# A change to a kernel

A Trainium2 kernel in raw Bass. Each change is traced through the code before it is run; then its result is given, and at the end why.

## The inputs

From the reference program:

~~~python
D_MODEL = 2048
BATCH = 1
SEQ = 256
DEPTH = 2
N_A_LAYERS = DEPTH // 2
N_B_LAYERS = DEPTH - N_A_LAYERS
EPS = 1e-6
GLA_HEADS = 4
GLA_DK = D_MODEL // 2
GLA_DV = D_MODEL
GLA_HK = GLA_DK // GLA_HEADS
GLA_HV = GLA_DV // GLA_HEADS
GLA_GATE_RANK = 16
GLA_GATE_TAU = 16.0
GLA_CHUNK = 64
GLA_IN = 2 * GLA_DK + 2 * GLA_DV + GLA_GATE_RANK
DIFF_HEAD_DIM = 128
DIFF_HEADS = D_MODEL // (2 * DIFF_HEAD_DIM)
DIFF_VDIM = 2 * DIFF_HEAD_DIM
DIFF_QK = DIFF_HEADS * 2 * DIFF_HEAD_DIM
DIFF_V = DIFF_HEADS * DIFF_VDIM
Q_BLOCK = 128
D_FF = -(-8 * D_MODEL // (3 * 256)) * 256
kernel_name = "yoco_gla_diffattn_hybrid"
_drawn_inputs = setup_inputs
def setup_inputs(seed: int = 0) -> dict:
    key = jax.random.key(seed)
    ks = jax.random.split(key, 24)
    f32 = jnp.float32
    def w(k, shape, fan_in):
        return jax.random.normal(k, shape, f32) * (fan_in ** -0.5)
    def gain(k, shape):
        return 1.0 + 0.02 * jax.random.normal(k, shape, f32)
    return {
        "x": jax.random.normal(ks[0], (BATCH, SEQ, D_MODEL), f32),
        "gla_attn_norm": gain(ks[1], (N_A_LAYERS, D_MODEL)),
        "gla_w_in": w(ks[2], (N_A_LAYERS, D_MODEL, GLA_IN), D_MODEL),
        "gla_w_alpha2": w(ks[3], (N_A_LAYERS, GLA_GATE_RANK, GLA_DK), GLA_GATE_RANK),
        "gla_b_alpha": 0.1 * jax.random.normal(ks[4], (N_A_LAYERS, GLA_DK), f32),
        "gla_head_norm": gain(ks[5], (N_A_LAYERS, GLA_HV)),
        "gla_w_out": w(ks[6], (N_A_LAYERS, GLA_DV, D_MODEL), GLA_DV),
        "kv_norm": gain(ks[7], (D_MODEL,)),
        "w_kv": w(ks[8], (D_MODEL, DIFF_QK + DIFF_V), D_MODEL),
        "k_norm": gain(ks[9], (DIFF_HEAD_DIM,)),
        "diff_attn_norm": gain(ks[10], (N_B_LAYERS, D_MODEL)),
        "diff_w_q": w(ks[11], (N_B_LAYERS, D_MODEL, DIFF_QK), D_MODEL),
        "diff_q_norm": gain(ks[12], (N_B_LAYERS, DIFF_HEAD_DIM)),
        "diff_lambda_q1": 0.1 * jax.random.normal(ks[13], (N_B_LAYERS, DIFF_HEAD_DIM), f32),
        "diff_lambda_k1": 0.1 * jax.random.normal(ks[14], (N_B_LAYERS, DIFF_HEAD_DIM), f32),
        "diff_lambda_q2": 0.1 * jax.random.normal(ks[15], (N_B_LAYERS, DIFF_HEAD_DIM), f32),
        "diff_lambda_k2": 0.1 * jax.random.normal(ks[16], (N_B_LAYERS, DIFF_HEAD_DIM), f32),
        "diff_head_norm": gain(ks[17], (N_B_LAYERS, DIFF_VDIM)),
        "diff_w_out": w(ks[18], (N_B_LAYERS, DIFF_V, D_MODEL), DIFF_V),
        "ffn_norm": gain(ks[19], (DEPTH, D_MODEL)),
        "ffn_w_in": w(ks[20], (DEPTH, D_MODEL, 2 * D_FF), D_MODEL),
        "ffn_w_out": w(ks[21], (DEPTH, D_FF, D_MODEL), D_FF),
    }
def setup_inputs(seed=0):
    import zlib
    import numpy as np
    out = dict(_drawn_inputs(seed))
    spreads = {}
    factors = {'gla_head_norm': 3.921,
     'kv_norm': 4.338,
     'k_norm': 5.731,
     'diff_attn_norm': 6.477,
     'diff_q_norm': 6.87,
     'diff_lambda_q1': 64.0,
     'diff_lambda_k1': 30.572,
     'diff_head_norm': 29.309,
     'ffn_norm': 2.838}
    for name, (base, spread) in spreads.items():
        noise = np.random.default_rng([zlib.crc32(name.encode()), seed]).standard_normal(out[name].shape)
        drawn = base * np.exp(spread * noise) if base else spread * noise
        out[name] = __import__('jax').numpy.asarray(drawn.astype(out[name].dtype))
    for name, factor in factors.items():
        out[name] = (out[name] * factor).astype(out[name].dtype)
    return out
~~~

## The kernel

This version passes the check below. Parts that the changes do not touch are left out, as marked.

~~~python
import math
from contextlib import ExitStack
import numpy as np
import concourse.bass as bass
from concourse import mybir
F32 = mybir.dt.float32
F32R = mybir.dt.float32r
U32 = mybir.dt.uint32
ACT = mybir.ActivationFunctionType
ALU = mybir.AluOpType
AX_X = mybir.AxisListType.X
P = 128
D = 2048
S = 256
TB = S // P
CB = 512
KT = D // P
EPS = 1e-6
H_G, DK, DV, RANK, CHUNK = 4, D // 2, D, 16, 64
HK, HV = DK // H_G, DV // H_G
# ... lines 21 to 26 left out
PAIRS = F // CB
# ... lines 28 to 31 left out
UNIT_KT = 2
SLOTS = 4
UB = KT // UNIT_KT
UBF = FKT // UNIT_KT
G_BLOCKS, O_BLOCKS, FI_BLOCKS, D_BLOCKS = 12, D // CB, 2 * PAIRS, 12
# ... lines 37 to 44 left out
def transpose_jobs():
# ... lines 46 to 48 left out
    for n, (name, j, is_split) in enumerate(order):
# ... lines 50 to 54 left out
def turn_jobs():
# ... lines 56 to 60 left out
    units["gla_o", 3] = UNIT0["gla_out"] + 2
    for n in range(4):
        units["gla_x", n] = UNIT0["gla_out"] + block_length("gla_out", n, UB) + 1
    for n in range(3):
        units["ffn0_x", n] = UNIT0["ffn_out0"] + UBF * (n + 1) + 1
    for n in range(4):
# ... lines 67 to 73 stand in the diff
        units["diff_x", n] = UNIT0["diff_out"] + block_length("diff_out", n, UB) + 1
    taken = {job: unit + 8 for job, unit in units.items()}
    for name in ("gla_x", "diff_x"):
        for n in range(1, 4):
            taken[name, n] = taken[name, n - 1] + 6
    return units, taken
# ... lines 80 to 86 left out
TURN = {job: n for n, job in enumerate(TURN_UNIT)}
TURN_SPLIT = {job: n for n, job in enumerate(job for job in TURN_UNIT if job[0] not in ("gla_qk", "diff_k", "diff_q"))}
XQ_SPOT = [(2, 6), (3, 6), (0, 5), (0, 7)]
XQ_ORDER = [2, 3, 0, 1]
GAIN = {"attn": 0, "ffn0": KT, "kv": 2 * KT, "diff": 3 * KT, "ffn1": 4 * KT, "gla_head": 5 * KT}
# ... lines 92 to 95 left out
GAIN_ROWS = GAIN["b_alpha"] + FT
# ... lines 97 to 102 left out
C_IDENT, C_DIST, C_MASK, C_KEEP = 0, P, P + S, 2 * P + S
C_COLS = C_KEEP + S
E_FROM, E_INVERSE, E_END, E_ACROSS, E_SECOND = 0, S, 2 * S, 2 * S + TB * CHUNK, 3 * S + TB * CHUNK - P
def constants():
# ... lines 107 to 109 left out
    out = np.zeros((P, C_COLS), np.float32)
    out[:, C_IDENT:C_IDENT + P] = i == c
# ... lines 112 to 116 left out
def trunk(nc, x_in, attn_norm, gla_w_in, w_alpha2, b_alpha, gla_head_norm, gla_w_out, kv_norm, w_kv, k_norm,
          diff_norm, diff_w_q, q_norm, lq1, lk1, lq2, lk2, diff_head_norm, diff_w_out, ffn_norm, ffn_w_in,
          ffn_w_out, const_in, out):
    with ExitStack() as ctx:
        def sb(name, shape, dt=F32, stack=ctx):
            return stack.enter_context(nc.sbuf_tensor(name, shape, dt))
        def sem(name):
            return ctx.enter_context(nc.semaphore(name))
# ... lines 125 to 131 left out
        xT = sb("xT", [P, 2, KT, S], F32R)
        raw = sb("raw", [P, SLOTS, UNIT_KT, CB])
        w_hi = sb("w_hi", [P, SLOTS, UNIT_KT, CB], F32R)
        w_lo = sb("w_lo", [P, SLOTS, UNIT_KT, CB], F32R)
        tok = sb("tok", [P, TB, CB])
        scratch = sb("scratch", [P, TB * CB])
        junk = sb("junk", [P, CB])
        const = sb("const", [P, C_MASK])
        gain_rows = sb("gain_rows", [GAIN_ROWS, P])
# ... lines 141 to 160 left out
        with ExitStack() as s1:
            tables = sb("tables", [P, C_COLS - C_MASK], F32, s1)
            g_at = sb("g_at", [P, H_G, 3, P], F32, s1)
            g_r = sb("g_r", [P, TB, DV], F32, s1)
            g_v = sb("g_v", [P, 2, TB, HV], F32, s1)
            a_raw = sb("a_raw", [P, KT, RANK], F32, s1)
            a_w = sb("a_w", [P, KT, GATE_ROWS], F32R, s1)
# ... lines 168 to 185 left out
            g_oT = sb("g_oT", [P, 2, KT, S], F32R, s1)
        with ExitStack() as s1:
            place("gap_h", 0, s1)
            hT = sb("hT", [P, 2, FKT, S], F32R, s1)
            x_turned = sb("x_turned", [P, 2, TB, CB], F32, s1)
        with ExitStack() as s1:
# ... lines 192 to 194 left out
            d_v = sb("d_v", [P, 2, TB, CB], F32, s1)
            probs = sb("probs", [P, 2, 3 * P], F32, s1)
            place("gap_d", 0, s1)
            with ExitStack() as s2:
                xT_q = sb("xT_q", [P, 2, KT, S], F32R, s2)
            d_oT = sb("d_oT", [P, 2, KT, S], F32R, s1)
            q_squares = sb("q_squares", [P, TB * CB], F32, s1)
            p_squares = sb("p_squares", [P, 6 * P], F32, s1)
            p_turned = sb("p_turned", [P, 6 * P], F32, s1)
        acc = [[ctx.enter_context(nc.psum_tensor(f"acc{p}{tb}", [P, CB], F32)) for tb in range(TB)] for p in range(2)]
        tps = [ctx.enter_context(nc.psum_tensor(f"tps{b}", [P, CB], F32)) for b in range(2)]
        side = [ctx.enter_context(nc.psum_tensor(f"side{b}", [P, CB], F32)) for b in range(2)]
        a_parts = a_w[:, :, :].rearrange("p k (n r) -> p k n r", n=3)
        ident = const[:, C_IDENT:C_IDENT + P]
        mask = tables[:, 0:P].bitcast(U32)
        dist = const[:, C_DIST:C_DIST + S]
        raw_in = [sem(f"raw_in{s}") for s in range(SLOTS)]
        hi_done = sem("hi_done")
        lo_done = sem("lo_done")
        unit_used = sem("unit_used")
        evacuated = [sem(f"evacuated{p}") for p in range(2)]
        t_done = [sem(f"t_done{b}") for b in range(2)]
# ... lines 217 to 222 stand in the diff
        gains_in = sem("gains_in")
        gains_t = sem("gains_t")
        gains_ready = sem("gains_ready")
        gate_in = sem("gate_in")
        small_in = sem("small_in")
        x_sq_done = sem("x_sq_done")
# ... lines 229 to 233 left out
        cleared = sem("cleared")
# ... lines 235 to 291 left out
        r_in = leaving(g_r[:, 0, 0:TB * CB])
# ... lines 293 to 297 left out
        q_in = leaving(d_q[:, 0:TB * CB // S, :].rearrange("q a n -> q (a n)"))
# ... lines 299 to 301 left out
        def turn_buffers(name, n):
# ... lines 303 to 308 left out
            if name == "diff_o" and n < 2:
# ... lines 310 to 312 left out
            if name == "diff_o" and n >= 2:
# ... lines 314 to 322 left out
        def turned(tb, at=squares_at):
# ... lines 324 to 326 left out
        def tile_of(dst, part, kt):
            return dst[:, part, kt, :].rearrange("q (b s t) -> q b s t", b=TB, t=SQ)
        def hidden(part, n, tb):
            return hT[:, part, bass.ds(4 * n, 4), tb * P:(tb + 1) * P].rearrange("q k (s t) -> q k s t", t=SQ)
        block = ctx.enter_context(nc.Block())
        @block.sync
        def _(sp):
# ... lines 334 to 342 stand in the diff
                                  ("diff_head", diff_head_norm[0]), ("b_alpha", b_alpha[0])):
                    load_gain(name, vec, gains_in)
                sp.dma_start(const[:, C_DIST:], const_in[:, C_DIST:C_MASK]).then_inc(tables_in, 16)
                sp.dma_start(tables[:, :], const_in[:, C_MASK:]).then_inc(tables_in, 16)
            def load(slot, u, src, rounds):
                if not isinstance(u, int) or u >= SLOTS:
                    sp.wait_ge(lo_done, u + 1 - SLOTS)
                sp.dma_start(raw[:, slot, :, :], src).then_inc(raw_in[slot], 16)
            all_moves = [(g, s) for g in range(P // SQ) for s in range(P // SQ)]
            def move_squares(layer, n, at):
                moves = all_moves[MOVES_BESIDE * (at - MOVE_UNIT):][:MOVES_BESIDE] if at >= MOVE_UNIT else []
                if at == MOVE_UNIT:
                    sp.wait_ge(h_squares, TB * PAIRS * layer + TB * (n + 1))
                for g, s in moves:
                    sp.dma_start(squares_at[g * SQ:(g + 1) * SQ, s], squares_in[s * SQ:(s + 1) * SQ, g]).then_inc(h_moved, 16)
            def move_probs(n, k):
                if k == 0:
                    sp.wait_ge(p_squared, n + 1)
                    if n:
                        sp.wait_ge(p_out, 2 * n)
                for g, s in all_moves[MOVES_BESIDE * k:][:MOVES_BESIDE]:
                    sp.dma_start(p_at[g * SQ:(g + 1) * SQ, s], p_in[s * SQ:(s + 1) * SQ, g]).then_inc(p_moved, 16)
            def load_block(phase, b, w, col, units=UB):
                rows = w.rearrange("(u j p) n -> u p j n", j=UNIT_KT, p=P)
                for k in range(units):
                    u = UNIT0[phase] + b * units + k
                    if phase.startswith("ffn_out") and b == 0:
                        move_squares(int(phase[-1]), PAIRS - 1, k)
# ... lines 371 to 378 stand in the diff
            def load_out(phase, w):
                rows = w.rearrange("(u j p) (b n) -> u p j b n", j=UNIT_KT, p=P, n=CB)
                for at in range(O_BLOCKS * UB):
                    b, k = spot(phase, at, UB)
                    u = UNIT0[phase] + at
                    load(u % SLOTS, u, rows[k, :, :, b, :], u // SLOTS)
            def load_pair(phase, w, i, layer=None):
                rows = w.rearrange("(u j p) (c n) -> u p j c n", j=UNIT_KT, p=P, n=CB)
                for at in range(2 * UB):
# ... lines 388 to 392 left out
                    load(at % SLOTS, UNIT0[phase] + 2 * UB * i + at, rows[k, :, :, half * PAIRS + i, :], None)
            def load_ffn(layer):
                load_pair(f"ffn_in{layer}", ffn_w_in[layer], 0)
                with sp.Fori(1, PAIRS) as i:
                    load_pair(f"ffn_in{layer}", ffn_w_in[layer], i, layer)
                for b in range(O_BLOCKS):
                    load_block(f"ffn_out{layer}", b, ffn_w_out[layer], b * CB, UBF)
            cols = [DK, DK + CB, 0, CB] + [2 * DK + DV + j * CB for j in range(4)] + [2 * DK + j * CB for j in range(4)]
            for b, col in enumerate(cols):
# ... lines 402 to 404 left out
            for b in range(D_BLOCKS):
                if b < 4:
                    load_block("diff_in", b, w_kv, b * CB)
                elif b < 8:
                    load_block("diff_in", b, diff_w_q[0], (b - 4) * CB)
                else:
                    load_block("diff_in", b, w_kv, D + (b - 8) * CB)
            load_out("diff_out", diff_w_out[0])
            load_ffn(1)
            tokens = out[0].rearrange("(t p) n -> p t n", p=P)
            for b in range(O_BLOCKS):
                for tb in range(TB):
                    sp.wait_ge(evacuated[b % 2], evac_count("ffn_out1", b) - 1 + tb)
                    sp.dma_start(tokens[:, tb, b * CB:(b + 1) * CB], x[:, tb, b * CB:(b + 1) * CB]).then_inc(out_done, 16)
            sp.wait_ge(out_done, 16 * O_BLOCKS * TB)
# ... lines 420 to 426 stand in the diff
            for n in range(6):
                pool.dma_start(gate_raw[n * RANK:(n + 1) * RANK, :], w_alpha2[0]).then_inc(small_in, 16)
            for n, vec in enumerate((lq1, lk1, lq2, lk2)):
                pool.dma_start(lam_rows[:, n, :], vec.broadcast_to([P, HD])).then_inc(small_in, 16)
            pool.wait_ge(cleared, 1)
            steps = 0
# ... lines 433 to 439 left out
            def move_turned(name, n):
# ... lines 441 to 445 left out
                src, dst = turn_buffers(name, n)
                for g, s in all_moves:
                    pool.dma_start(dst[g * SQ:(g + 1) * SQ, s], src[s * SQ:(s + 1) * SQ, g]).then_inc(turn_moved[TURN[name, n] % 2], 16)
# ... lines 449 to 454 left out
            for j in range(H_G):
# ... lines 456 to 475 left out
            for j in range(4):
                pool.wait_ge(o_sq_done, TB * H_G + 4 * (j + 1))
                factor(o_rstd, o_ms, o_sq, 4, 2 * HD, o_rstd_ready)
                move_turned("diff_o", j)
# ... lines 480 to 483 left out
        def _(pe):
            def unit(src, kt, n_kt, p, slot, u):
                pe.wait_ge(lo_done, u + 1)
                for j in range(UNIT_KT):
                    for tb in range(TB):
                        hi = src[:, 0, kt + j, tb * P:(tb + 1) * P]
                        lo = src[:, 1, kt + j, tb * P:(tb + 1) * P]
                        nc.tensor.matmul(acc[p][tb][:, :], hi, w_hi[:, slot, j, :], start=(kt + j == 0), stop=False)
                        nc.tensor.matmul(acc[p][tb][:, :], hi, w_lo[:, slot, j, :], start=False, stop=False)
# ... lines 493 to 498 stand in the diff
                for n, tile in enumerate(tiles):
                    last = nc.tensor.transpose(tps[half][:, n * P:(n + 1) * P], tile, ident)
                last.then_inc(t_done[half], 1)
            def transpose_block(pair, src, col=0):
                for half in range(2):
                    transposes(pair, half, [src[:, tb, col + (2 * half + k) * P:col + (2 * half + k + 1) * P]
                                            for k in range(2) for tb in range(TB)])
            def taken(name, b):
                for half in range(2):
                    pe.wait_ge(t_free[half], PAIR[name, b] + 1)
            def acc_is_free(phase, b):
                if BLOCK0[phase] + b >= 2:
# ... lines 511 to 521 stand in the diff
                pe.wait_ge(gains_ready, 2)
                for kt in range(KT):
                    for part in range(2):
                        last = nc.tensor.matmul(side[0][0:GATE_ROWS, 0:S], a_w[:, kt, :], xT[:, part, kt, :],
                                                start=(kt == 0 and part == 0), stop=(kt == KT - 1 and part == 1))
                last.then_inc(a_done, 1)
            def gate_full(n):
                if n == 0:
                    pe.wait_ge(a_T_ready, 1)
                    pe.wait_ge(gate_lo_done, 1)
                if n >= 2:
                    pe.wait_ge(z_out, n - 1)
                for e in range(2):
                    ft = 2 * n + e
                    last = nc.tensor.matmul(side[n % 2][:, e * S:(e + 1) * S], w_gate[:, ft * P:(ft + 1) * P], a_T[:, :],
                                            start=True, stop=True)
# ... lines 538 to 544 stand in the diff
                last.then_inc(row_done, 1)
            def gla_scores(h):
                pe.wait_ge(e_used, 2 * (h + 1))
                if h:
                    pe.wait_ge(at_free, h)
                out_ = side[0]
                for tb in range(TB):
# ... lines 552 to 564 left out
            def gla_output(h):
                pe.wait_ge(evacuated[h % 2], evac_count("gla_in", 8 + h))
                if h == 0:
                    pe.wait_ge(at_free, H_G)
                else:
                    pe.wait_ge(o_tok, h)
                nc.tensor.matmul(side[0][:, :], g_at[:, h, 0, :], g_v[:, h % 2, 0, :], start=True, stop=True)
                nc.tensor.matmul(side[1][:, :], g_at[:, h, 1, :], g_v[:, h % 2, 1, :], start=True, stop=False)
                nc.tensor.matmul(side[1][:, :], g_at[:, h, 2, :], g_v[:, h % 2, 0, :], start=False, stop=True).then_inc(o_done, 1)
# ... lines 574 to 591 stand in the diff
                        gate_full(1)
                    if b == 2 and k == 0:
                        gate_full(2)
                        gate_full(3)
                    if 5 <= b < 9 and k == 2:
                        gla_scores(b - 5)
                    if 9 <= b and k == 1:
                        gla_output(b - 9)
                    if k == 0:
                        acc_is_free("gla_in", b)
# ... lines 602 to 608 stand in the diff
                    before(at)
                    if k == 0:
                        acc_is_free(phase, b)
                    if b == 0 and src_job and k in (0, 4, 6):
                        turn_taken(src_job, max(1, k // 2))
                    u = UNIT0[phase] + at
                    unit(src, 2 * k, n_kt, b % 2, u % SLOTS, u)
            def turn_x(phase, b, x_name):
                pe.wait_ge(evacuated[b % 2], evac_count(phase, b))
                transpose_block(PAIR[x_name, b], x, b * CB)
# ... lines 619 to 621 left out
            out_phase("gla_out", g_oT, KT, UB, gla_tail, "gla_o")
            def ffn_pair(layer, i, x_name=None):
                phase = f"ffn_in{layer}"
                for at in range(2 * UB):
# ... lines 626 to 632 left out
                    unit(xT, 2 * k, KT, half, at % SLOTS, UNIT0[phase] + 2 * UB * i + at)
# ... lines 634 to 642 left out
            def scores(h):
                if h == 0:
                    pe.wait_ge(o_tok, H_G)
# ... lines 646 to 649 left out
                for c in range(2):
                    nc.tensor.matmul(side[0][:, c * P:(c + 1) * P], d_q[:, 2 * h + c, 0:P], d_k[:, 2 * h + c, 0:P],
                                     start=True, stop=True)
                    last = nc.tensor.matmul(side[1][:, c * S:(c + 1) * S], d_q[:, 2 * h + c, P:S], d_k[:, 2 * h + c, :],
                                            start=True, stop=True)
                last.then_inc(s_done, 1)
            def diff_output(n):
# ... lines 657 to 659 left out
                else:
                    pe.wait_ge(o_tok, H_G + n)
                pe.wait_ge(p_out, 2 * (n + 1))
                for e in range(2):
                    h, cols = 2 * n + e, slice(e * S, (e + 1) * S)
                    nc.tensor.matmul(side[0][:, cols], d_at[:, h, 2, :], d_v[:, n % 2, 0, cols], start=True, stop=True)
                    nc.tensor.matmul(side[1][:, cols], d_at[:, h, 0, :], d_v[:, n % 2, 0, cols], start=True, stop=False)
                    last = nc.tensor.matmul(side[1][:, cols], d_at[:, h, 1, :], d_v[:, n % 2, 1, cols], start=False, stop=True)
                last.then_inc(o_done, 1)
            for b in range(D_BLOCKS):
                for k in range(UB):
# ... lines 671 to 686 left out
                    u = UNIT0["diff_in"] + b * UB + k
                    unit(xT_q if 4 <= b < 8 else xT, 2 * k, KT, b % 2, u % SLOTS, u)
            def diff_tail(at):
                if at == 1:
                    diff_output(3)
            out_phase("diff_out", d_oT, KT, UB, diff_tail, "diff_o")
# ... lines 693 to 699 stand in the diff
                    act.wait_ge(unit_used, u + 1 - SLOTS)
                nc.scalar.activation(w_hi[:, slot, :, :], raw[:, slot, :, :], ACT.Copy).then_inc(hi_done, 1)
            def split_ahead(u):
                if u + SLOTS < UNITS:
                    split(u % SLOTS, u + SLOTS, u // SLOTS + 1)
            def gained(half, pair, dst, kt, gain):
# ... lines 706 to 714 left out
            def turned_high(name, n, dst, gain_of):
                all_moved(act, name, n)
                for k in range(4):
                    kt = 4 * n + k
                    last = nc.scalar.activation(tile_of(dst, 0, kt), turned_tile(k, turn_buffers(name, n)[1]), ACT.Copy,
                                                scale=gains[:, gain_of(kt):gain_of(kt) + 1])
                last.then_inc(turn_hi, 1)
            squares = {x_sq_done: 0, o_sq_done: 0}
            last_square = []
            def square_sum(dst, src, done):
                if last_square:
                    act.wait_ge(*last_square[-1])
                nc.scalar.activation(junk[:, 0:src.shape[1]], src, ACT.Square, accum_out=dst).then_inc(done, 1)
                squares[done] += 1
                last_square.append((done, squares[done]))
# ... lines 730 to 735 stand in the diff
                    square_sum(x_sq[:, tb, b:b + 1], x[:, tb, b * CB:(b + 1) * CB], x_sq_done)
            def block_out(phase, b, dst, func=ACT.Copy):
                act.wait_ge(unit_used, block_end(phase, b))
                for tb in range(TB):
                    nc.scalar.activation(dst(tb), acc[b % 2][tb][:, :], func, scale=rstd[:, tb:tb + 1]).then_inc(evacuated[b % 2], 1)
            act.wait_ge(gains_t, 1)
            nc.scalar.activation(gains[:, 0:KT], side[0][:, 0:KT], ACT.Copy).then_inc(gains_ready, 1)
            act.wait_ge(gains_ready, 1)
            def gains_out():
                act.wait_ge(gains_t, 2)
                nc.scalar.activation(gains[:, KT:GAIN_ROWS], side[0][:, KT:GAIN_ROWS], ACT.Copy)
                nc.scalar.activation(gains[:, GAIN["q_scaled"]:GAIN["q_scaled"] + 1], side[0][:, GAIN["q"]:GAIN["q"] + 1],
                                     ACT.Copy, scale=HD ** -0.5)
                nc.scalar.activation(gains[:, GAIN["diff_head_scaled"]:GAIN["diff_head_scaled"] + 2],
                                     side[0][:, GAIN["diff_head"]:GAIN["diff_head"] + 2], ACT.Copy,
                                     scale=1.0 - LAMBDA_INIT).then_inc(gains_ready, 1)
                act.wait_ge(gains_ready, 2)
            def x_high(n):
                gained(n % 2, n // 2, xT, 2 * n, [GAIN["attn"] + 2 * n, GAIN["attn"] + 2 * n + 1])
            for n in range(SLOTS):
# ... lines 756 to 783 left out
            def gla_o_squares(h):
# ... lines 785 to 787 left out
                for tb in range(TB):
                    square_sum(o_sq[:, tb:tb + 1], side[tb][:, :], o_sq_done)
# ... lines 790 to 795 left out
            for b in range(G_BLOCKS):
                for k in range(UB):
# ... lines 798 to 803 left out
                    if b == 0 and k == 5:
                        act.wait_ge(gate_in, 16)
                        nc.scalar.activation(a_parts[:, :, :, 0:RANK], a_raw[:, :, :].unsqueeze(2).broadcast_to([P, KT, 3, RANK]),
# ... lines 807 to 816 left out
                    if k == 0 and 5 <= b <= 8:
                        block_out("gla_in", b - 1, lambda tb: g_r[:, tb, (b - 5) * CB:(b - 4) * CB], ACT.Silu)
                    if k == 0 and 9 <= b:
                        gla_v_out(b - 9)
                    if b == 1 and k == 3:
                        act.wait_ge(row_done, 1)
                        nc.scalar.activation(rstd_row[:, :], side[1][0:GATE_ROWS, 0:S], ACT.Copy).then_inc(row_ready, 1)
# ... lines 824 to 834 left out
                    if 10 <= b and k == 3:
                        turned_high("gla_o", b - 10, g_oT, gla_o_gain)
                    split_ahead(UNIT0["gla_in"] + b * UB + k)
            def out_phase(phase, units, x_name, gain, before):
                for at in range(O_BLOCKS * units):
                    u = UNIT0[phase] + at
                    before(u)
                    for n in range(3):
                        if x_name and at == block_length(phase, n, units) + 1:
                            x_squares(phase, n)
                        if x_name and u == TURN_TAKEN[x_name, n]:
                            turned_high(x_name, n, xT, lambda kt: GAIN[gain] + kt)
                    split_ahead(u)
            def gla_tail(u):
# ... lines 849 to 852 left out
                for n in (2, 3):
                    if u == TURN_TAKEN["gla_o", n]:
                        turned_high("gla_o", n, g_oT, gla_o_gain)
# ... lines 856 to 860 left out
            def ffn_pair(layer, i, jobs, gate_length=UB):
                phase = f"ffn_in{layer}"
                for half in range(2):
                    for k in range(UB):
                        jobs(half * UB + k)
                        if half * UB + k == gate_length:
                            act.wait_ge(unit_used, UNIT0[phase] + gate_length + 2 * UB * i)
                            act.wait_ge(evacuated[1], TB * (BLOCK0[phase] // 2) + TB * i)
                            for tb in range(TB):
                                nc.scalar.activation(scratch[:, tb * CB:(tb + 1) * CB], acc[0][tb][:, :], ACT.Silu,
                                                     scale=rstd[:, tb:tb + 1]).then_inc(evacuated[0], 1)
                        at = half * UB + k
                        split(at % SLOTS, UNIT0[phase] + SLOTS + at + 2 * UB * i,
                              UNIT0[phase] // SLOTS + 1 + at // SLOTS + (2 * UB // SLOTS) * i)
            def ffn(layer, before_phase, x_name, gain, next_name, next_gain, n_rstd):
                phase = f"ffn_in{layer}"
                gate_length = block_length(phase, 0, UB)
                def first(at):
                    if at == 1:
                        x_squares(before_phase, 3)
                    for n in (2, 3):
                        if UNIT0[phase] + at == TURN_TAKEN[x_name, n]:
                            turned_high(x_name, n, xT, lambda kt: GAIN[gain] + kt)
# ... lines 884 to 909 left out
            def diff_o_squares(n):
                act.wait_ge(o_done, H_G + n + 1)
                act.wait_ge(o_rstd_ready, H_G + n)
                act.wait_ge(g_sq_done, 8 * 8)
                for tb in range(TB):
                    for e in range(2):
                        square_sum(o_sq[:, 2 * tb + e:2 * tb + e + 1], side[tb][:, e * S:(e + 1) * S], o_sq_done)
            def diff_o_gain(kt):
# ... lines 918 to 933 left out
            def diff_v_out(n):
                if n >= 2:
                    act.wait_ge(o_done, H_G + n - 1)
                block_out("diff_in", 8 + n, lambda tb: d_v[:, n % 2, tb, :])
            def qk_squares(n):
                act.wait_ge(unit_used, block_end("diff_in", n))
# ... lines 940 to 944 left out
                for g in range(8):
# ... lines 946 to 948 left out
                    nc.scalar.activation(junk[:, cols], acc[n % 2][tb][:, cols], ACT.Square, scale=rstd[:, tb:tb + 1],
                                         accum_out=g_sq[:, g:g + 1]).then_inc(g_sq_done, 1)
            for b in range(D_BLOCKS):
                for k in range(UB):
                    if b == 0 and k == 1:
                        x_squares("ffn_out0", 3)
                    if b == 0 and k == 3:
# ... lines 956 to 966 stand in the diff
                    if 6 <= b <= 9 and k == (6 if b < 9 else 5):
                        row_exps(2 * (b - 6) + 1)
                    if (b, k) in ((10, 0), (10, 4), (11, 2)):
# ... lines 970 to 977 stand in the diff
                    split_ahead(UNIT0["diff_in"] + b * UB + k)
            def diff_tail(u):
                if u == UNIT0["diff_out"]:
                    diff_v_out(3)
                if u == UNIT0["diff_out"] + 1:
                    diff_o_squares(3)
                for n in (2, 3):
                    if u == TURN_TAKEN["diff_o", n]:
                        turned_high("diff_o", n, d_oT, diff_o_gain)
# ... lines 987 to 989 left out
        def _(dve):
# ... lines 991 to 996 left out
            def split(slot, u):
                dve.wait_ge(hi_done, u + 1)
                nc.vector.tensor_tensor(w_lo[:, slot, :, :], raw[:, slot, :, :], w_hi[:, slot, :, :].bitcast(F32),
                                        ALU.subtract).then_inc(lo_done, 1)
            def split_ahead(u):
                if u + SLOTS < UNITS:
                    split(u % SLOTS, u + SLOTS)
# ... lines 1004 to 1014 left out
            def turn(name, n, src):
                dst = turn_buffers(name, n)[0]
                for tb in range(TB):
                    nc.vector.transpose(dst[:, :, tb, :, :].rearrange("q g k t -> q k g t"),
                                        src(tb).rearrange("q (k g t) -> q k g t", g=P // SQ, t=SQ)).then_inc(turn_squares, 1)
            def turned_low(name, n, dst, gain_of):
                dve.wait_ge(turn_hi, TURN_SPLIT[name, n] + 1)
                for k in range(4):
                    kt = 4 * n + k
                    for tb in range(TB):
                        last = nc.vector.scalar_tensor_tensor(
                            tile_of(dst, 1, kt)[:, tb], turned_tile(k, turn_buffers(name, n)[1])[:, tb], gains[:, gain_of(kt):gain_of(kt) + 1],
                            tile_of(dst, 0, kt)[:, tb].bitcast(F32), ALU.mult, ALU.subtract)
                last.then_inc(turn_lo, 1)
                dve.wait_ge(turn_lo, TURN_SPLIT[name, n] + 1)
# ... lines 1030 to 1032 left out
            def x_add(phase, b, units):
                dve.wait_ge(unit_used, block_end(phase, b, units))
                for tb in range(TB):
                    cols = x[:, tb, b * CB:(b + 1) * CB]
                    nc.vector.tensor_tensor(cols, acc[b % 2][tb][:, :], cols, ALU.add).then_inc(evacuated[b % 2], 1)
            def x_low(n):
                gained(n % 2, n // 2, xT, 2 * n, [GAIN["attn"] + 2 * n, GAIN["attn"] + 2 * n + 1])
            dve.wait_ge(gains_ready, 1)
            for n in range(SLOTS):
                x_low(n)
                split(n, n)
            def rstd_diagonal():
                dve.wait_ge(rstd_ready, 1)
                for tb in range(TB):
                    last = nc.vector.tensor_scalar(rstd_diag[:, tb, :], ident, rstd[:, tb:tb + 1], None, ALU.mult)
                last.then_inc(diag_ready, 1)
            def a_out():
                dve.wait_ge(a_done, 1)
                dve.wait_ge(row_ready, 1)
                nc.vector.tensor_tensor(a_full[A_LOW, :], side[0][A_LOW, 0:S], rstd_row[A_LOW, :], ALU.mult)
                link(nc.vector.tensor_tensor(a_T[:, :], side[0][0:GATE_ROWS, 0:S], rstd_row[:, :], ALU.mult))
                nc.vector.tensor_tensor(a_T[A_LOW, :], a_full[A_LOW, :], a_T[A_LOW, :].bitcast(F32),
                                        ALU.subtract).then_inc(a_T_ready, 1)
            def gate_out(n):
                dve.wait_ge(z_done, n + 1)
                for e in range(2):
                    bias = GAIN["b_alpha"] + 2 * n + e
                    last = nc.vector.tensor_scalar(log_a[:, n // 2, (n % 2 * 2 + e) * S:(n % 2 * 2 + e + 1) * S],
                                                   side[n % 2][:, e * S:(e + 1) * S], gains[:, bias:bias + 1], None, ALU.add)
# ... lines 1062 to 1074 left out
            def decay_products(ft):
# ... lines 1076 to 1080 left out
                                               ALU.mult, ALU.mult)
                nc.vector.scalar_tensor_tensor(q_far[:, ft, CHUNK:], q[:, P + CHUNK:S], scale, e[:, E_SECOND:E_SECOND + CHUNK],
                                               ALU.mult, ALU.mult)
                link(nc.vector.tensor_tensor(k_next[:, ft, :, :], k.rearrange("p (b c) -> p b c", b=TB)[:, :, 0:CHUNK],
                                             e[:, E_END:E_END + TB * CHUNK].rearrange("p (b c) -> p b c", b=TB), ALU.mult))
                nc.vector.scalar_tensor_tensor(q, q, scale, e[:, E_FROM:E_FROM + S], ALU.mult, ALU.mult)
# ... lines 1087 to 1093 stand in the diff
                for tb in range(TB):
                    nc.vector.tensor_copy(g_at[0:CHUNK, h, tb, CHUNK:P],
                                          side[0][0:CHUNK, 2 * P + tb * CHUNK:2 * P + (tb + 1) * CHUNK])
                nc.vector.tensor_copy(g_at[:, h, 2, :], side[0][:, 3 * P:4 * P]).then_inc(at_free, 1)
            def gla_o_out(h):
                if h == 0:
                    dve.wait_ge(gains_ready, 2)
                dve.wait_ge(o_rstd_ready, h + 1)
                for tb in range(TB):
                    last = nc.vector.scalar_tensor_tensor(tok[:, tb, :], side[tb][:, :], o_rstd[:, tb:tb + 1],
# ... lines 1104 to 1116 left out
            for b in range(G_BLOCKS):
                for k in range(UB):
                    if b == 0 and k < 4:
                        x_low(k + 4)
                    if b == 0 and k == 6:
                        dve.wait_ge(a_hi_done, 1)
                        nc.vector.tensor_tensor(a_parts[:, :, :, RANK:2 * RANK],
                                                a_raw[:, :, :].unsqueeze(2).broadcast_to([P, KT, 3, RANK]),
# ... lines 1125 to 1162 left out
                    if 10 <= b and k == 3:
                        turned_low("gla_o", b - 10, g_oT, gla_o_gain)
# ... lines 1165 to 1167 left out
            def turn_x(phase, n, x_name):
                dve.wait_ge(evacuated[n % 2], evac_count(phase, n))
                turn(x_name, n, lambda tb: x[:, tb, n * CB:(n + 1) * CB])
            def out_phase(phase, units, x_name, gain, before):
                for at in range(O_BLOCKS * units):
# ... lines 1173 to 1177 left out
                    for n in range(3):
                        if x_name and u == TURN_TAKEN[x_name, n]:
                            turned_low(x_name, n, xT, lambda kt: GAIN[gain] + kt)
# ... lines 1181 to 1184 left out
            def gla_tail(u):
                if u == TURN_UNIT["gla_o", 3]:
                    gla_o_out(3)
                for n in (2, 3):
                    if u == TURN_TAKEN["gla_o", n]:
                        turned_low("gla_o", n, g_oT, gla_o_gain)
            out_phase("gla_out", UB, "gla_x", "ffn0", gla_tail)
            def h_out(layer, n):
                phase = f"ffn_in{layer}"
                dve.wait_ge(unit_used, UNIT0[phase] + 2 * UB + 2 * UB * n)
                dve.wait_ge(evacuated[0], TB * (BLOCK0[phase] // 2 + 1) + TB * n)
                for tb in range(TB):
                    nc.vector.scalar_tensor_tensor(tok[:, tb, :], acc[1][tb][:, :], rstd[:, tb:tb + 1],
                                                   scratch[:, tb * CB:(tb + 1) * CB], ALU.mult, ALU.mult).then_inc(evacuated[1], 1)
# ... lines 1199 to 1208 left out
            def ffn_pair(layer, i, jobs):
                phase = f"ffn_in{layer}"
                for half in range(2):
                    for k in range(UB):
                        jobs(half, k)
                        at = half * UB + k
                        split(at % SLOTS, UNIT0[phase] + SLOTS + at + 2 * UB * i)
            def ffn(layer, before_phase, x_name, gain, next_name, next_gain, n_sum):
                phase = f"ffn_in{layer}"
                def first(half, k):
# ... lines 1219 to 1223 left out
                    for n in (2, 3):
                        if u == TURN_TAKEN[x_name, n]:
                            turned_low(x_name, n, xT, lambda kt: GAIN[gain] + kt)
# ... lines 1227 to 1243 left out
            def qk_norm(n):
                dve.wait_ge(g_rstd_ready, n + 1)
                for tb in range(TB):
                    nc.vector.tensor_tensor(tok[:, tb, :].rearrange("p (g d) -> p g d", d=HD),
                                            acc[n % 2][tb][:, :].rearrange("p (g d) -> p g d", d=HD),
# ... lines 1249 to 1271 left out
            def softmax(h):
# ... lines 1273 to 1278 left out
                nc.vector.scalar_tensor_tensor(s1, dist.unsqueeze(1).broadcast_to([P, 2, S]), slope,
                                               side[1][:, :].rearrange("p (c n) -> p c n", c=2), ALU.mult, ALU.add)
                link(nc.vector.scalar_tensor_tensor(s0, dist[:, P:S].unsqueeze(1).broadcast_to([P, 2, P]), slope,
                                                    side[0][:, 0:2 * P].rearrange("p (c n) -> p c n", c=2), ALU.mult, ALU.add))
# ... lines 1283 to 1302 left out
            def diff_o_out(n):
                if n == 0:
                    all_moved(dve, "diff_q", 3)
                dve.wait_ge(o_rstd_ready, H_G + n + 1)
                for tb in range(TB):
                    last = nc.vector.tensor_tensor(tok[:, tb, :].rearrange("p (e n) -> p e n", e=2),
                                                   side[tb][:, :].rearrange("p (e n) -> p e n", e=2),
                                                   o_rstd[:, 2 * tb:2 * tb + 2].unsqueeze(2).broadcast_to([P, 2, S]), ALU.mult)
                last.then_inc(o_tok, 1)
                dve.wait_ge(o_tok, H_G + n + 1)
                turn("diff_o", n, lambda tb: tok[:, tb, :])
            def diff_o_gain(kt):
                return GAIN["diff_head_scaled"] + kt % 2
            for b in range(D_BLOCKS):
                for k in range(UB):
                    if b == 0 and k == 0:
                        x_add("ffn_out0", 3, UBF)
                    if b == 0 and k == 3:
                        gained_block("ffn0_x", 3, xT, lambda kt: GAIN["kv"] + kt)
                    if b == 0 and k == 4:
                        x_sum(2)
                    if 1 <= b <= 8 and k == 1:
                        qk_norm(b - 1)
                    if 7 <= b <= 10 and k == 0:
                        probs_turn(b - 7)
                    if 6 <= b <= 9 and k == (3 if b < 9 else 2):
# ... lines 1329 to 1337 stand in the diff
                            xq_low(n)
                    split_ahead(UNIT0["diff_in"] + b * UB + k)
            def diff_tail(u):
                if u == TURN_UNIT["diff_o", 3]:
                    diff_o_out(3)
                for n in (2, 3):
                    if u == TURN_TAKEN["diff_o", n]:
                        turned_low("diff_o", n, d_oT, diff_o_gain)
# ... lines 1346 to 1364 left out
~~~

## The check

Each version is built for the chip and then run in the instruction-level simulator with its race detector on. The run must end, and the outputs must be finite and agree with the reference within bounds. A version can fail by a data race, a semaphore race, a deadlock, NaN or inf, wrong values, a read of memory that it has not written, or a refusal by the build. The simulator fills memory that was never written with NaN and refuses most reads of bytes that still belong to an earlier tile. The race detector takes semaphore waits and drains, with what follows from them, as order. Queue order serves between TensorE's matmuls and transposes, except in the row-tile case below; on another engine it does not order a compute instruction's write after an earlier compute instruction's read, whatever the distance. It also counts as data races, when nothing orders them, two engines on one PSUM bank and 32-partition quadrant, reads included; two matmuls from different row tiles of one tiling mode into one bank and quadrant; and two Pool instructions in which different Q7 cores both read or both write the same 16 partitions, the cores being counted from each operand's start partition. A wait on an engine's compute instruction covers its earlier compute instructions. Most reads of SBUF or PSUM bytes last written under another tensor's name are refused, padding included.

## Change 1, to the kernel above

~~~diff
--- before.py
+++ after.py
@@ -67,7 +67,7 @@
         units["diff_k", n] = UNIT0["diff_in"] + UB * (n + 1) + 1
     for n in range(4):
         units["diff_q", n] = UNIT0["diff_in"] + UB * (n + 5) + 1
-    for n, at in enumerate((UB * 10 + 1, UB * 10 + 5, UB * 11 + 4)):
+    for n, at in enumerate((UB * 10 + 1, UB * 10 + 5, UB * 11 + 5)):
         units["diff_o", n] = UNIT0["diff_in"] + at
     units["diff_o", 3] = UNIT0["diff_out"] + 2
     for n in range(4):
@@ -217,6 +217,7 @@
         t_hi = [sem(f"t_hi{b}") for b in range(2)]
         t_free = [sem(f"t_free{b}") for b in range(2)]
         x_in_sem = [sem(f"x_in{g}") for g in range(4)]
+        x_first_in = sem("x_first_in")
         ident_in = sem("ident_in")
         tables_in = sem("tables_in")
         attn_gain_in = sem("attn_gain_in")
@@ -334,9 +335,8 @@
             def load_gain(name, vec, done):
                 rows = vec.rearrange("(r p) -> r p", p=P)
                 sp.dma_start(gain_rows[GAIN[name]:GAIN[name] + rows.shape[0], :], rows).then_inc(done, 16)
-            sp.dma_start(ident, const_in[:, C_IDENT:C_IDENT + P]).then_inc(ident_in, 16)
-            load_gain("attn", attn_norm[0], attn_gain_in)
             tokens_in = x_in[0].rearrange("(t p) n -> p t n", p=P)
+            sp.dma_start(x[:, :, 0:CB // 2], tokens_in[:, :, 0:CB // 2]).then_inc(x_first_in, 16)
             def load_tables():
                 for name, vec in (("ffn0", ffn_norm[0]), ("kv", kv_norm), ("diff", diff_norm[0]), ("ffn1", ffn_norm[1]),
                                   ("gla_head", gla_head_norm[0]), ("k", k_norm), ("q", q_norm[0]),
@@ -371,8 +371,10 @@
                     if phase == "diff_in" and b >= 8:
                         move_probs(b - 8, k)
                     load(u % SLOTS, u, rows[k, :, :, col:col + CB], u // SLOTS)
-                    if u < 3:
-                        g = u + 1
+                    if u == 0:
+                        sp.dma_start(x[:, :, CB // 2:CB], tokens_in[:, :, CB // 2:CB]).then_inc(x_in_sem[0], 16)
+                    if 1 <= u < 4:
+                        g = u
                         sp.dma_start(x[:, :, g * CB:(g + 1) * CB], tokens_in[:, :, g * CB:(g + 1) * CB]).then_inc(x_in_sem[g], 16)
                     if u == SLOTS - 1:
                         load_tables()
@@ -420,7 +422,8 @@
         @block.gpsimd
         def _(pool):
             nc.gpsimd.memset(neg_half[:, :], -0.5).then_inc(cleared, 1)
-            nc.gpsimd.memset(g_at[:, :, :, :], 0.0).then_inc(cleared, 1)
+            nc.gpsimd.memset(g_at[:, 0, :, :], 0.0).then_inc(cleared, 1)
+            nc.gpsimd.memset(g_at[:, 1:H_G, :, :], 0.0).then_inc(cleared, 1)
             nc.gpsimd.memset(ones[:, :], 1.0).then_inc(cleared, 1)
             pool.wait_ge(raw_in[2], 16)
             pool.dma_start(a_raw[:, :, :], gla_w_in[0].rearrange("(k p) n -> p k n", p=P)[:, :, 2 * DK + 2 * DV:]).then_inc(gate_in, 16)
@@ -493,6 +496,19 @@
                         last = nc.tensor.matmul(acc[p][tb][:, :], lo, w_hi[:, slot, j, :], start=False,
                                                 stop=(kt + j == n_kt - 1))
                 last.then_inc(unit_used, 1)
+            def first_unit(src, kt, n_kt, p, slot, u):
+                pe.wait_ge(hi_done, u + 1)
+                for j in range(UNIT_KT):
+                    for tb in range(TB):
+                        for part in range(2):
+                            nc.tensor.matmul(acc[p][tb][:, :], src[:, part, kt + j, tb * P:(tb + 1) * P], w_hi[:, slot, j, :],
+                                             start=(kt + j == 0 and part == 0), stop=False)
+                pe.wait_ge(lo_done, u + 1)
+                for j in range(UNIT_KT):
+                    for tb in range(TB):
+                        last = nc.tensor.matmul(acc[p][tb][:, :], src[:, 0, kt + j, tb * P:(tb + 1) * P], w_lo[:, slot, j, :],
+                                                start=False, stop=(kt + j == n_kt - 1))
+                last.then_inc(unit_used, 1)
             def transposes(pair, half, tiles):
                 if not isinstance(pair, int) or pair > 0:
                     pe.wait_ge(t_free[half], pair)
@@ -511,11 +527,20 @@
                     pe.wait_ge(evacuated[b % 2], evac_count(phase, b) - TB)
             def gains_turn(rows):
                 nc.tensor.transpose(side[0][:, 0:rows], gain_rows[0:rows, :], ident[0:rows, 0:rows]).then_inc(gains_t, 1)
+            def zeros(count):
+                for _ in range(count):
+                    nc.tensor.matmul(side[1][:, 0:2 * P], g_at[:, 0, 0, :], g_at[:, 0, 0:2, :].rearrange("p c n -> p (c n)"),
+                                     start=True, stop=True)
+            pe.wait_ge(cleared, 2)
+            zeros(4)
             pe.wait_ge(ident_in, 16)
             pe.wait_ge(attn_gain_in, 16)
             gains_turn(KT)
             def x_job(n):
-                pe.wait_ge(x_in_sem[n // 2], 16)
+                if n == 0:
+                    pe.wait_ge(x_first_in, 16)
+                else:
+                    pe.wait_ge(x_in_sem[n // 2], 16)
                 transposes(n // 2, n % 2, [x[:, tb, (2 * n + k) * P:(2 * n + k + 1) * P] for k in range(2) for tb in range(TB)])
             def gate_low():
                 pe.wait_ge(a_lo_done, 1)
@@ -538,7 +563,7 @@
                 last.then_inc(z_done, 1)
             def rstd_rows():
                 pe.wait_ge(diag_ready, 1)
-                pe.wait_ge(cleared, 3)
+                pe.wait_ge(cleared, 4)
                 for tb in range(TB):
                     last = nc.tensor.matmul(side[1][0:GATE_ROWS, tb * P:(tb + 1) * P], ones[:, :], rstd_diag[:, tb, :],
                                             start=True, stop=True)
@@ -574,18 +599,21 @@
             def turn_taken(name, n):
                 pe.wait_ge(turn_lo, TURN_SPLIT[name, n] + 1)
             x_job(0)
+            zeros(1)
             x_job(1)
             for b in range(G_BLOCKS):
                 for k in range(UB):
-                    if b == 0 and k + 2 < 8:
+                    if b == 0 and k == 1:
+                        x_job(2)
+                    if b == 0 and 1 <= k < 6:
                         x_job(k + 2)
                     if b == 0 and k == 6:
                         pe.wait_ge(gains_in, 16 * 9)
                         pe.wait_ge(gains_ready, 1)
                         gains_turn(GAIN_ROWS)
-                    if b == 1 and k == 1:
+                    if b == 1 and k == 2:
                         gate_low()
-                    if b == 1 and k == 2:
+                    if b == 1 and k == 3:
                         rstd_rows()
                     if b == 1 and k == 6:
                         gate_full(0)
@@ -602,7 +630,7 @@
                     if b == 0:
                         pe.wait_ge(t_free[k % 2], k // 2 + 1)
                     u = UNIT0["gla_in"] + b * UB + k
-                    unit(xT, 2 * k, KT, b % 2, u % SLOTS, u)
+                    (first_unit if b == 0 else unit)(xT, 2 * k, KT, b % 2, u % SLOTS, u)
             def out_phase(phase, src, n_kt, units, before, src_job=None):
                 for at in range(O_BLOCKS * units):
                     b, k = spot(phase, at, units)
@@ -693,7 +721,8 @@
             ffn(1, "diff_x")
         @block.scalar
         def _(act):
-            act.dma_start(x[:, :, 0:CB], x_in[0].rearrange("(t p) n -> p t n", p=P)[:, :, 0:CB]).then_inc(x_in_sem[0], 16)
+            act.dma_start(ident, const_in[:, C_IDENT:C_IDENT + P]).then_inc(ident_in, 16)
+            act.dma_start(gain_rows[0:KT, :], attn_norm[0].rearrange("(r p) -> r p", p=P)).then_inc(attn_gain_in, 16)
             def split(slot, u, rounds):
                 act.wait_ge(raw_in[slot], 16 * (rounds + 1))
                 if not isinstance(u, int) or u >= SLOTS:
@@ -730,6 +759,7 @@
             def x_squares(phase, b):
                 if phase is None:
                     act.wait_ge(x_in_sem[b], 16)
+                    act.wait_ge(x_first_in, 16)
                 else:
                     act.wait_ge(evacuated[b % 2], evac_count(phase, b))
                 for tb in range(TB):
@@ -956,11 +986,11 @@
                         gained_block("ffn0_x", 3, xT, lambda kt: GAIN["kv"] + kt)
                     if k == 3 and 2 <= b <= 5:
                         heads_out("diff_k", b - 2, d_k, "k")
-                    if k == 1 and 6 <= b <= 9:
+                    if 6 <= b <= 9 and k == (1 if b < 9 else 0):
                         heads_out("diff_q", b - 6, d_q, "q_scaled")
                     if k == 0 and 1 <= b <= 8:
                         qk_squares(b - 1)
-                    if k == 0 and 9 <= b:
+                    if 9 <= b and k == (1 if b == 9 else 0):
                         diff_v_out(b - 9)
                     if 6 <= b <= 9 and k == (3 if b < 9 else 2):
                         row_exps(2 * (b - 6))
@@ -970,8 +1000,8 @@
                         diff_o_squares((b - 10) * 2 + (k == 4))
                     if 8 <= b and k == 1:
                         probs_out(b - 8)
-                    if (b, k) in ((10, 6), (11, 3)):
-                        turned_high("diff_o", b - 10, d_oT, diff_o_gain)
+                    if (b, k) in ((11, 1), (11, 4)):
+                        turned_high("diff_o", int(k == 4), d_oT, diff_o_gain)
                     for n in range(4):
                         if (b, k) == XQ_SPOT[n]:
                             xq_high(n)
@@ -1087,7 +1117,7 @@
                 nc.vector.tensor_tensor(k, k, e[:, E_INVERSE:E_INVERSE + S], ALU.mult).then_inc(e_used, 1)
             def scores_out(h):
                 dve.wait_ge(at_done, h + 1)
-                dve.wait_ge(cleared, 2)
+                dve.wait_ge(cleared, 3)
                 dve.wait_ge(tables_in, 32)
                 nc.vector.copy_predicated(g_at[:, h, 0, :], mask, side[0][:, 0:P])
                 link(nc.vector.copy_predicated(g_at[:, h, 1, :], mask, side[0][:, P:2 * P]))
@@ -1329,9 +1359,9 @@
                         softmax(2 * (b - 6))
                     if 6 <= b <= 9 and k == (6 if b < 9 else 5):
                         softmax(2 * (b - 6) + 1)
-                    if (b, k) in ((10, 6), (11, 3)):
-                        turned_low("diff_o", b - 10, d_oT, diff_o_gain)
-                    if (b, k) in ((10, 1), (10, 5), (11, 4)):
+                    if (b, k) in ((11, 1), (11, 4)):
+                        turned_low("diff_o", int(k == 4), d_oT, diff_o_gain)
+                    if (b, k) in ((10, 1), (10, 5), (11, 5)):
                         diff_o_out((b - 10) * 2 + (k == 5))
                     for n in range(4):
                         if (b, k) == XQ_SPOT[n]:
~~~

### Trace

1. Hunks in order.
- `TURN_UNIT["diff_o", 2]` goes from UB*11+4 to UB*11+5, which also moves its `taken` unit.
- New semaphore `x_first_in`.
- SP loads x columns 0:256 first; the ident and attn gain loads leave SP.
- SP sends x 256:512 after unit 0, and x group g after unit g for g = 1..3.
- Pool splits the `g_at` memset, so `cleared` counts 1 to 4.
- PE gains `first_unit` on acc[0], and `zeros` on side[1] reading g_at[:, 0].
- `x_job` waits change; `cleared` 3 becomes 4; x_job, `gate_low` and `rstd_rows` change places.
- ACT issues the ident and attn gain DMAs; `x_squares` gets another wait.
- ACT `heads_out` for diff_q 3 moves to (9,0) and `diff_v_out(0)` to (9,1); `turned_high` moves to (11,1) and (11,4).
- DVE `cleared` 2 becomes 3; `turned_low` goes to (11,1) and (11,4), `diff_o_out(2)` to (11,5).

2. x loading. Do the two semaphores cover the bytes? x_job(0) reads tiles 0 and 1, columns 0:256, after `x_first_in`. x_job(1) reads 256:512 after `x_in_sem[0]`, now incremented once, by SP. x_job(2) reads 512:768 after `x_in_sem[1]`. Groups 1, 2, 3 are sent at u = 1, 2, 3, each once. `x_squares(None, 0)` reads 0:512 and waits for both. No SP wait stands before unit 4's load, so every x DMA is issued freely.

3. Ident and gains. The ACT DMA writes gain_rows[0:16], and `GAIN["attn"]` is 0. PE waits `ident_in` and `attn_gain_in` before `gains_turn(KT)`. The later `gains_turn(GAIN_ROWS)` has those waits behind it, plus 16*9 for the nine vectors of `load_tables`. DVE reads ident only in `rstd_diagonal`, after `t_done` waits inherited from PE.

4. `cleared`. Pool increments: neg_half 1, g_at[:, 0] 2, g_at[:, 1:4] 3, ones 4. PE `zeros` needs head 0 and waits 2. `scores_out` needs all of g_at and waits 3. `rstd_rows` needs ones and waits 4. Pool's own wait of 1 still means neg_half. All increments come from one engine, in order.

5. `zeros`. The operands are F32, K = 128, M = 128, N = 256: 1 KiB per partition, inside one bank. start=True overwrites, as the Trainium skill's PSUM page says of `first_mm`. The next printed side[1] user is `rstd_rows`, on PE itself, and ACT reads only after `row_done`. Nobody else reads side[1] before that in the printed lines. DVE later writes g_at[:, 0] behind `at_done`, a PE increment that covers these reads. Both row spans are full, so no row-tile clash arises with x_job, which writes tps.

6. `first_unit`. Is xT's low part there when lo_done has not been waited for? Before the call, PE waits `t_free[k % 2] >= k // 2 + 1`. The same wait frees tps after DVE's low pass, which follows ACT's high pass through `t_hi`; the body of `gained` is left out, but tps could not be reused safely otherwise. w_hi is covered by hi_done u+1, w_lo by the second wait.
Start is set once per bank, at kt+j = 0, part 0. The nine-product structure is unchanged: hi·hi, lo·hi, hi·lo. Stop comes at kt+j = 15 on the last product of each tb. `unit_used` follows lo_done, so ACT's overwrite of w_hi and w_lo's reuse stay ordered.

7. Does putting job 2 after unit 0 stall? DVE does x_low(0), split(0), x_low(1), split(1), x_low(2). PE does job 0, job 1, unit 0 (needs hi_done 1, lo_done 1), job 2 (t_free[0] >= 1), job 3 (t_free[1] >= 1), unit 1, job 4 (t_free[0] >= 2), unit 2. Unit 0 needs only split(0), which DVE issues before x_low(2). The ACT loop body is left out; if it pairs x_high(n) with split(n), as DVE does, the chain runs. Job 7 is at k = 5, after unit 4, whose split DVE does in its iteration 0; DVE needs job 7 only in iteration 3. No cycle.

8. `gate_low` and `rstd_rows` one unit later. ACT at (1,3) waits `row_done`; by then it has issued splits up to unit 14. PE issues `rstd_rows` before unit 11, needing units up to 10. Unit 10 was split in iteration 6. DVE's split of 10 is also from iteration 6, ahead of any block-1 wait. `gate_full(0)` stays at (1,6), after `gate_low`.

9. diff_q and diff_v. `diff_q` 3 is turned by DVE at (8,1), so ACT at (9,0), unit 72, waits on moves whose inputs are seven units old. `diff_v_out(0)` at (9,1) needs block 8 finished (unit 71) and frees acc[0] for block 10, which PE wants at unit 80. PE's place for `diff_output(0)` is left out; ACT's `diff_o_squares(0)` at (10,0) suggests it lies near there, past (9,1).

10. diff_o in diff_in. DVE turns job 0 at (10,1), job 1 at (10,5), job 2 at (11,5); it takes 0 at (11,1) and 1 at (11,4). Previously jobs 0 and 1 were also both live together, since 0 was taken at (10,6), and 1 was taken before 2 was turned; both relations survive. PE at diff_out k = 0 waits for job 1, from DVE position 92, before 96. Index: `int(k == 4)` gives 0 and 1. `diff_output(3)` at 97 needs o_tok from DVE position 93. `diff_o_squares(3)` at ACT 97 follows it. That closes as well.

11. Job 2's taking. TURN_TAKEN goes from 92+8 = 100 to 93+8 = 101, diff_out+5. PE waits for job 2 at (b, k) = (0,4). DVE at position 5 has already done split of at 8, which needs unit at 4 used. So (0,4) must not stand at at = 4. `spot` is left out. Job 3 is taken at +10 and PE waits for it at (0,6), so (0,6) must be at 10 or later, and blocks 0 and 1 are interleaved. If k 0..3 of both blocks go first, (0,4) is at = 8 and position 5 is early. An ordering with k 0..5 of block 0 first would hang. The printed lines do not select it; halving at k = 4 fits the waits at k 4 and 6 best.

12. Weighing. No printed line yields a certain fault. The main residual risk is a hang at job 2's new taking unit, then the unseen ACT start loop and the unseen place of `diff_output(0)`. The riskiest new access is `first_unit`'s read of xT part 1 before lo_done, closed by `pe.wait_ge(t_free[k % 2], k // 2 + 1)`. The forecast is a pass.

Verdict before the run: it passes the check (chance of passing: 77 in 100).

### Result

The version deadlocked.

~~~text
DeadlockException: Deadlock detected!
simulate(): machine quiescent with 17 timeline(s) still parked — deadlock:
  core 0 I-10728: parked on SemWait { wait: SyncWait { sync_type: semaphore, id: 153, ant_name: Some("o_done"), wait_mode: sem_ge_imm, wait_value: Some(8), wait_reg: None }, receive_overhead_ns: 4 }
  core 0 I-12837: parked on SemWait { wait: SyncWait { sync_type: semaphore, id: 155, ant_name: Some("o_rstd_ready"), wait_mode: sem_ge_imm, wait_value: Some(8), wait_reg: None }, receive_overhead_ns: 7 }
  core 0 I-1982: parked on SemWait { wait: SyncWait { sync_type: semaphore, id: 172, ant_name: Some("turn_squares"), wait_mode: sem_ge_imm, wait_value: Some(52), wait_reg: None }, receive_overhead_ns: 8 }
[cut]
~~~

## Trying a fix

The printed part of the message, which is cut, shows ACT waiting for `o_done` 8 in `diff_o_squares(3)`, DVE for `o_rstd_ready` 8 in `diff_o_out(3)`, and likely Pool for `turn_squares` 52 in `move_turned("diff_o", 2)`. Change 1 moved the third DVE spot from (11, 4) to (11, 5) but kept the index `(b - 10) * 2 + (k == 5)`. At (11, 4) it gave 2 + 0; at (11, 5) it gives 2 + 1. Job 2 is never turned, and job 3 is asked for early. Pool cannot finish job 2 and compute the eighth `o_rstd`; PE's `diff_output(3)` lacks `o_tok` 7, so `o_done` 8 never comes. Step 10 checked only the index of `turned_low`. A repair must make the three calls 0, 1, 2; mending the index keeps the moved spot. ACT's `(k == 4)` indices are right at their printed spots.

~~~diff
--- before.py
+++ after.py
@@ -1363,5 +1363,5 @@
                         turned_low("diff_o", int(k == 4), d_oT, diff_o_gain)
                     if (b, k) in ((10, 1), (10, 5), (11, 5)):
-                        diff_o_out((b - 10) * 2 + (k == 5))
+                        diff_o_out(2 if b == 11 else int(k == 5))
                     for n in range(4):
                         if (b, k) == XQ_SPOT[n]:
~~~

The calls become 0 at (10, 1), 1 at (10, 5) and 2 at (11, 5), so `o_tok` reaches 7 before DVE's job 3. PE can then run `diff_output(3)`, and ACT and Pool follow. The patch adds no wait or increment. The risk is what the hang hid: job 2's taking at `diff_out` + 5 against PE's wait at (0, 4), whose place rests on the left-out `spot`, and any later race. The earlier phases already ran, so a pass is likely. Chance of passing: 86 in 100.

The patched version passed the check.

The run confirms the index repair; the patched version was not run on a chip. It cures the fault: DVE now turns job 2 at (11, 5), so the program itself differs. No wait is added, and nothing of change 1 is given up. Job 2's taking at `diff_out` + 5, a doubt that rested on the left-out `spot`, also passes. `(b - 10) * 2 + ((b, k) == (10, 5))` would mend the same line as well.

## Why change 1 failed

A wait can end only if its increment depends neither on work queued behind the wait, directly or through other engines, nor on work that is never issued. The code decides this: DVE raises `o_tok` inside `diff_o_out`, so a job skipped there cannot be made good once DVE is parked in a later one. The old slot protected the line, since `(k == 5)` was false at (11, 4). The Trainium skill's page on debugging hangs lists an unsatisfiable set of semaphore waits as a cause, so a chip would hang too (not run).

The trace in hindsight. Step 10 failed: "DVE turns job 0 at (10,1), job 1 at (10,5), job 2 at (11,5)". It took the job numbers from the intent of the change and never evaluated the argument of `diff_o_out`, an unchanged line printed just beneath the changed tuple. The same step did evaluate `int(k == 4)`, the sibling expression that the change had rewritten. Its later claim that `o_tok` for `diff_output(3)` comes from position 93 falls with it, and so does its "That closes as well". Step 1 already had the same error: it lists "`diff_o_out(2)` to (11,5)", where the code calls `diff_o_out(3)`.

Step 11 named a possible hang at job 2's later taking unit. The patched version keeps that move and passes, so it was no fault. Step 6 speaks of a "nine-product structure"; `first_unit` has three products per tile, hi·hi, lo·hi and hi·lo. Step 12 ranked the wrong risk first, and its "No printed line yields a certain fault" is false: the printed selector skips job 2, and PE's printed `o_tok` wait in `diff_output(3)` depends on that job.

To carry over. When a job's (block, unit) slot moves, recompute every index expression that derives the job number from b and k, unchanged lines included, for each tuple in the list. A term such as `(k == 5)` can change value at the new slot.
